# Two transformer-like blocks: mixers, gated FFN, attention, product-key experts, embedding gate

A Trainium2 kernel in raw Bass, and a series of changes to it. Each change is traced through the code, then its result is given.

The SP queue streams 595 weight panels of 128 by 2048 floats through the four slots of `ring`; `landed[s]` counts each slot's arrivals, and panel n is loaded only after `panel_done` reaches n - 3. The PE multiplies each projection panel with its source activations (`hn`, `merged` or `y`) into PSUM bank `p % 4`, and writes that bank again only after `evac_done` shows the output four places earlier has been taken out. Banks 4 to 7, and at times all eight, carry scores, sums of squares and accumulations, which semaphores hand between the PE, DVE and Activation. Repeated stages run in `Fori` loops whose wait targets grow with the loop index, and `Count` keeps the totals. In the expert stage Pool and DVE build one-hot blocks `oh2` and `oh1` per token, and the PE multiplies them into PSUM for the gate table `G`.

## The inputs

The reference program's inputs, by name, type and shape:

~~~text
x: float32 [1, 256, 2048]
mix_norm: float32 [1, 2048]
w_in: float32 [1, 2048, 12040]
s5_lam_re: float32 [1, 32, 64]
s5_lam_im: float32 [1, 32, 64]
s5_log_dt: float32 [1, 32]
s5_b_re: float32 [1, 32, 64, 16]
s5_b_im: float32 [1, 32, 64, 16]
s5_c_re: float32 [1, 32, 16, 64]
s5_c_im: float32 [1, 32, 16, 64]
s5_d: float32 [1, 512]
s5_w_glu: float32 [1, 512, 512]
s5_b_glu: float32 [1, 512]
hg_lower_bounds: float32 [1, 768]
hg_norm: float32 [1, 768]
ml_conv_w: float32 [1, 4, 768]
ml_conv_b: float32 [1, 768]
ml_w_qk: float32 [1, 4, 192, 384]
ml_b_ig: float32 [1, 4]
ml_b_fg: float32 [1, 4]
ml_norm: float32 [1, 768]
w_branch: float32 [1, 2048, 2048]
w_out: float32 [1, 2048, 2048]
ffn_norm: float32 [1, 2048]
ffn_w_up: float32 [1, 2048, 11264]
ffn_conv_w: float32 [1, 3, 11264]
ffn_conv_b: float32 [1, 11264]
ffn_w_down: float32 [1, 5632, 2048]
final_norm: float32 [2048]
p_2: float32 [1, 1, 256, 256]
positions_2: int32 [1, 256]
mix_norm_gain_2: float32 [1, 2048]
w_in_2: float32 [1, 2048, 2112]
w_pool_2: float32 [1, 4, 256, 256]
pool_scale_2: float32 [1, 1024]
q_lat_gain_2: float32 [1, 512]
kv_lat_gain_2: float32 [1, 512]
w_uq_2: float32 [1, 512, 1536]
w_ukv_2: float32 [1, 512, 2048]
q_norm_gain_2: float32 [1, 192]
k_norm_gain_2: float32 [1, 192]
w_out_2: float32 [1, 2048, 2048]
ffn_norm_gain_2: float32 [1, 2048]
w_pq_2: float32 [1, 2048, 2048]
sub_k1_2: float32 [1, 8, 128, 128]
sub_k2_2: float32 [1, 8, 128, 128]
expert_u_2: float32 [1, 16384, 2048]
expert_v_2: float32 [1, 16384, 2048]
ple_norm_gain_2: float32 [1, 2048]
w_ple_gate_2: float32 [1, 2048, 2048]
w_ple_proj_2: float32 [1, 256, 2048]
~~~

## The kernel

This version passes the check below. Parts that the changes do not touch are left out, as marked.

~~~python
from contextlib import ExitStack
import numpy as np
import concourse.bass as bass
from concourse import mybir
F32 = mybir.dt.float32
I32 = mybir.dt.int32
U32 = mybir.dt.uint32
ALU = mybir.AluOpType
ACT = mybir.ActivationFunctionType
AX = mybir.AxisListType
P = 128
T = 256
D = 2048
KD = D // P
EPS = 1e-6
SLOTS = 4
BANK = 512
S5_TILES = 16
HG = 6
MH, MD = 4, 192
FT = 44
AH = 8
PH = 8
TOPK = 16
NK = 128
NEG = -1e30
TWO_PI = 2 * np.pi
PI_A = 6.28125
PI_B = float(np.float32(np.round((TWO_PI - PI_A) * 2 ** 21) / 2 ** 21))
PI_C = float(np.float32(TWO_PI - PI_A - PI_B))
ROUND = 1.5 * 2 ** 23
PANELS = {}
_n = 0
for _name, _k in (("u", 4), ("s5", 1), ("q", 6), ("f", 6), ("i", 6), ("og", 6), ("glu", 1), ("cx", 6),
                  ("v", 6), ("o", 6), ("if", 1), ("ga", 8), ("qk", 2), ("ga2", 8), ("gb", 16), ("merge", 32),
                  ("wout", 16), ("up", 2 * FT), ("down", FT), ("in2", 17), ("pool", 1), ("uq", 2),
                  ("uqr", 1), ("ukn", 2), ("ukv", 2), ("wout2", 16), ("pq", 16), ("subk", 1),
                  ("eu", NK), ("ev", NK), ("pp", 2), ("pg", 16)):
    PANELS[_name] = _n
    _n += _k
NPANELS = _n
COL = {}
_n = 0
for _name, _k in (("mix", 16), ("ffn", 16), ("final", 16), ("mix2", 16), ("ffn2", 16), ("ple", 16),
                  ("lam_re", 16), ("lam_im", 16), ("log_dt", 16), ("s5_d", 4), ("b_glu", 4),
                  ("hg_lb", 6), ("hg_norm", 6), ("conv_w", 24), ("conv_b", 6), ("ml_norm", 6),
                  ("b_ig", 1), ("b_fg", 1), ("fconv", 8 * FT), ("pool_scale", 8), ("q_lat", 4),
                  ("kv_lat", 4), ("qn_n", 1), ("qn_r", 1), ("kn_n", 1), ("kn_r", 1)):
    COL[_name] = _n
    _n += _k
NCOL = _n
CC = {}
_n = 0
for _name, _k in (("ident", P), ("ones", P), ("iota", P), ("invfreq", 1), ("perm", 64)):
    CC[_name] = _n
    _n += _k
NCONST = _n
MC = {}
_n = 0
for _name, _k in (("hgmask", 8 * P), ("causal", P), ("sel", MH * P), ("tidx", T), ("chunkmask", 3 * P),
                  ("invcnt", 4 * T)):
    MC[_name] = _n
    _n += _k
NMIX = _n
ARENA = 35392
OUT = {}
_n = 0
for _name, _k in (("z", 79), ("gc", 16), ("wout", 16), ("up", 2 * FT), ("in2", 17), ("wout2", 16),
                  ("pq", 16), ("eu", NK), ("pg", 16)):
    OUT[_name] = _n
    _n += _k
def head_parts(h):
    c, out = h * MD, []
    while c < (h + 1) * MD:
        n = min(P - c % P, (h + 1) * MD - c)
        out.append((c // P, c % P, n, c - h * MD))
        c += n
    return out
class Count:
    def __init__(self, eng, sem):
        self.eng, self.sem, self.base, self.i, self.per, self.k = eng, sem, 0, None, 0, 0
    def value(self):
        return self.base + self.k if self.i is None else self.i * self.per + (self.base + self.k)
    def mark(self, ins):
        ins.then_inc(self.sem, 1)
        self.k += 1
    def link(self, ins):
        self.mark(ins)
        self.eng.wait_ge(self.sem, self.value())
    def enter(self, i, per):
        self.base, self.k, self.i, self.per = self.base + self.k, 0, i, per
    def leave(self, times):
        assert self.k == self.per, (self.k, self.per)
        self.base, self.k, self.i = self.base + times * self.per, 0, None
def two_blocks_kernel(nc, xT, stream, params, consts, mixc, pT, pos, outT):
    ctx = ExitStack()
    with ctx:
        def sem(name):
            return ctx.enter_context(nc.semaphore(name))
        def sb(name, shape, dt=F32):
            return ctx.enter_context(nc.sbuf_tensor(name, shape, dt))
        ring = sb("ring", [P, SLOTS, D])
        res = sb("res", [P, KD * T])
        hn = sb("hn", [P, KD * T])
        par = sb("par", [P, NCOL])
        con = sb("con", [P, NCONST])
        rstd = sb("rstd", [P, T])
        cols = sb("cols", [P, 64])
        arena = sb("arena", [P, ARENA])
        ps = ctx.enter_context(nc.psum_tensor("ps", [P, 8, BANK], F32))
        def area(at, n, parts=P):
            assert at + n <= ARENA, (at, n)
            return arena[0:parts, at:at + n]
        Y0, W0 = 79 * T, 95 * T
        W1 = W0 + NMIX
        z = area(0, 79 * T)
        y = area(Y0, 16 * T)
        mixcon = area(W0, NMIX)
        def zt(k, n=1):
            return z[:, k * T:(k + n) * T]
        def yt(k, n=1):
            return y[:, k * T:(k + n) * T]
        def pc(name, k=0, n=1):
            return par[:, COL[name] + k:COL[name] + k + n]
        def mc(name, n, k=0, parts=P):
            return mixcon[0:parts, MC[name] + k:MC[name] + k + n]
        ident, ones, iota = (con[:, CC[c]:CC[c] + P] for c in ("ident", "ones", "iota"))
        ZU, ZQ, ZF, ZI, ZG, ZC, ZV, ZO, ZIF, ZGA, ZGB = 0, 4, 10, 16, 22, 28, 34, 40, 46, 47, 63
# ... lines 129 to 162 left out
        G = area(0, NK * T)
# ... lines 164 to 176 left out
        TAIL = NK * T
# ... lines 178 to 192 left out
        S = {k: sem(k) for k in (
# ... lines 194 to 207 left out
        def _(sp):
            sp.dma_start(par[:], params).then_inc(par_in, 16)
            sp.dma_start(con[:], consts).then_inc(con_in, 16)
            sp.dma_start(res[:], xT).then_inc(x_in, 16)
            for s in range(SLOTS):
                sp.dma_start(ring[:, s, :], stream[s]).then_inc(landed[s], 16)
            sp.dma_start(mixcon, mixc).then_inc(mix_in, 16)
            with sp.Fori(1, NPANELS // SLOTS) as r:
                for s in range(SLOTS):
# ... lines 217 to 219 left out
            for n in range(NPANELS // SLOTS * SLOTS, NPANELS):
                sp.wait_ge(panel_done, n - 3)
                sp.dma_start(ring[:, n % SLOTS, :], stream[n]).then_inc(landed[n % SLOTS], 16)
            for q in range(4):
                sp.wait_ge(S["out_ready"], 4 * q + 4)
# ... lines 225 to 227 left out
        def _(pe):
            def arrive(n, i=None, per=0):
                v = 16 * (n // SLOTS + 1)
                pe.wait_ge(landed[n % SLOTS], v if i is None else i * (16 * per // SLOTS) + v)
            def slot(n, k, m=P, rows=slice(0, P)):
                return ring[rows, n % SLOTS, k * P:k * P + m]
            def project(n, p, src, i=None, pern=0, perp=0):
                arrive(n, i, pern)
                if i is not None:
                    pe.wait_ge(evac_done, i * perp + (p - 3))
                elif p >= 4:
                    pe.wait_ge(evac_done, p - 3)
                for k in range(KD):
                    mm = pe.matmul(ps[:, p % 4, 0:T], slot(n, k), src[:, k * T:(k + 1) * T],
                                   start=(k == 0), stop=(k == KD - 1))
                mm.then_inc(panel_done, 1)
            def project_loop(n, p, count, src):
                done = 4 if p == 0 else 0
                turns = (count - done) // 4
                for j in range(done):
                    project(n + j, p + j, src)
                if turns > 1:
                    with pe.Fori(0, turns) as i:
                        for j in range(done, done + 4):
                            project(n + j, p + j, src, i, 4, 4)
                    done += 4 * turns
                for j in range(done, count):
                    project(n + j, p + j, src)
            def sum_squares(r, sq, tiles, bank=4):
                for k in range(tiles):
                    if k % (tiles // 4) == 0:
                        pe.wait_ge(rms_sq, 4 * r + k // (tiles // 4) + 1)
                    mm = pe.matmul(ps[:, bank, 0:T], ones, sq[:, k * T:(k + 1) * T], start=(k == 0), stop=(k == tiles - 1))
                mm.then_inc(rms_ss, 1)
            def accumulate_all(n, count, src):
                def one(n, rhs, i=None, first=False, end=False):
                    arrive(n, i, 4)
                    for m in range(KD):
                        mm = pe.matmul(ps[:, m // 2, (m % 2) * T:(m % 2 + 1) * T], slot(n, m), rhs,
                                       start=first and m % 2 == 0, stop=end, skip_group_check=True)
                    mm.then_inc(panel_done, 1)
# ... lines 269 to 282 left out
            def s5_inputs(g):
                pe.wait_ge(evac_done, g + 1)
                if g:
                    pe.wait_ge(S["s5_pre"], g)
                for j in range(4):
                    rows = slice(32 * j, 32 * j + 32)
                    for c in range(2):
                        mm = pe.matmul(ps[:, 4 + j, c * T:(c + 1) * T], s5b[rows, c * 512 + g * P:c * 512 + (g + 1) * P],
                                       zt(ZU + g)[rows, :], start=True, stop=True, skip_group_check=True)
                mm.then_inc(S["s5_bu"], 1)
            def s5_outputs(g):
                pe.wait_ge(S["s5_state"], g + 1)
                for j in range(4):
                    out = ps[32 * j:32 * j + 32, 4, 0:T]
                    at = (4 * g + j) * 32
                    pe.matmul(out, s5c[:, at:at + 32], s5re[:, j * T:(j + 1) * T], start=True, stop=False)
                    mm = pe.matmul(out, s5c[:, 512 + at:512 + at + 32], s5im[:, j * T:(j + 1) * T], start=False, stop=True)
                mm.then_inc(S["s5_y"], 1)
            for g in range(4):
                s5_inputs(g)
                project_loop(PANELS["q"] + 6 * g, ZQ + 6 * g, 6, hn)
                s5_outputs(g)
            n = PANELS["glu"]
# ... lines 306 to 311 left out
            def hg_values(h):
                if h == 0:
                    pe.wait_ge(evac_done, ZG)
                    pe.wait_ge(S["ya_done"], 1)
                else:
                    pe.wait_ge(S["hg_masked"], 3 * h)
                for b in range(2):
                    mm = pe.transpose(ps[:, 6, b * P:(b + 1) * P], zt(ZI + h)[:, b * P:(b + 1) * P], ident)
                mm.then_inc(S["hg_vt"], 1)
# ... lines 321 to 339 left out
            def hg_output(h):
                pe.wait_ge(S["hg_masked"], 3 * h + 3)
                pe.matmul(ps[:, 5, 0:P], hvt[:, 0:P], hms[:, 0:P], start=True, stop=True, skip_group_check=True)
                pe.matmul(ps[:, 5, P:T], hvt[:, P:T], hms[:, P:T], start=True, stop=False, skip_group_check=True)
                pe.matmul(ps[:, 5, P:T], hvt[:, 0:P], hms[:, T:T + P], start=False, stop=True,
                          skip_group_check=True).then_inc(S["hg_o"], 1)
            for h in range(HG):
                hg_values(h)
                hg_scores(h)
                project_loop(PANELS["cx"] + 3 * h, ZC + 3 * h, 3, hn)
                hg_output(h)
            project_loop(PANELS["if"], ZIF, 1, hn)
            pe.wait_ge(S["hg_sq"], 1)
            for h in range(HG):
                mm = pe.matmul(ps[:, 4 + h // 2, (h % 2) * T:(h % 2 + 1) * T], ones, zt(ZF + h), start=True, stop=True,
                               skip_group_check=True)
            mm.then_inc(S["hg_ss"], 1)
            project_loop(PANELS["ga"], ZGA, 8, hn)
            pe.wait_ge(S["ml_ca"], 1)
            pe.wait_ge(S["yb_done"], 1)
# ... lines 360 to 392 left out
                pe.matmul(ps[:, 4, 0:T], sel, mrow[:, 4 * T:5 * T], start=True, stop=True, skip_group_check=True)
                pe.matmul(ps[:, 4, T:2 * T], sel, mrow[:, 5 * T:6 * T], start=True, stop=True,
                          skip_group_check=True).then_inc(S["ml_bc"], 1)
                for b in range(2):
                    for ki, (kt, k0, kr, _) in enumerate(head_parts(h)):
                        mm = pe.matmul(ps[:, 5, b * T:b * T + T - b * P],
                                       mca[k0:k0 + kr, kt * T + b * P:kt * T + (b + 1) * P],
                                       zt(ZC + kt)[k0:k0 + kr, b * P:T], start=(ki == 0), stop=(ki == 1),
                                       skip_group_check=True)
                mm.then_inc(S["ml_sc"], 1)
            def ml_sums(h):
                pe.wait_ge(S["ml_p"], h + 1)
                pe.matmul(ps[:, 6, 0:T], ones, mp[:, 0:T], start=True, stop=False, skip_group_check=True)
                pe.matmul(ps[:, 6, P:T], ones, mp[:, T:3 * P], start=False, stop=True, skip_group_check=True)
                for mi, (tile, r0, rows, _) in enumerate(head_parts(h)):
                    c = tile * P + r0
                    pe.matmul(ps[r0:r0 + rows, 7, mi * T:(mi + 1) * T], mvt[:, c:c + rows], mp[:, 0:T],
                              start=True, stop=False, skip_group_check=True)
                    mm = pe.matmul(ps[r0:r0 + rows, 7, mi * T + P:(mi + 1) * T], mvt[:, HG * P + c:HG * P + c + rows],
                                   mp[:, T:3 * P], start=False, stop=True, skip_group_check=True)
                mm.then_inc(S["ml_nd"], 1)
            for h in range(MH):
                ml_scores(h)
                project_loop(PANELS["ga2"] + 6 * h, ZGA + 8 + 6 * h, 6, hn)
                ml_sums(h)
            pe.wait_ge(S["ml_sq"], 1)
            for h in range(MH):
                for ki, (kt, k0, kr, _) in enumerate(head_parts(h)):
                    mm = pe.matmul(ps[:, 4 + h, 0:T], ones[k0:k0 + kr, :],
                                   mca[k0:k0 + kr, kt * T:(kt + 1) * T], start=(ki == 0), stop=(ki == 1),
                                   skip_group_check=True)
            mm.then_inc(S["ml_ss"], 1)
            def merge(m, i=None):
                n = PANELS["merge"] + 2 * m
                project(n, OUT["gc"] + m, hn, i, 8, 4)
                arrive(n + 1, i, 8)
                if m == 0:
                    pe.wait_ge(S["yc_done"], 1)
                if m >= 2:
                    pe.wait_ge(S["branch_read"], m - 1 if i is None else i * 4 + (m - 1))
                for k in range(KD):
                    part = 0 if k < 4 else 1 if k < 10 else 2
                    mm = pe.matmul(ps[:, 4 + 2 * (m % 2) + part // 2, (part % 2) * T:(part % 2 + 1) * T], slot(n + 1, k),
                                   yt(k), start=k in (0, 4, 10), stop=k in (3, 9, 15), skip_group_check=True)
                mm.then_inc(panel_done, 1)
            for m in range(4):
                merge(m)
            with pe.Fori(0, 3) as i:
                for m in range(4, 8):
                    merge(m, i)
            pe.wait_ge(S["merged_done"], KD)
            project_loop(PANELS["wout"], OUT["wout"], KD, merged)
            sum_squares(1, hn, KD)
            pe.wait_ge(rms_out, 2)
            project_loop(PANELS["up"], OUT["up"], 2 * FT, hn)
            pe.wait_ge(S["ff_out"], FT)
            pe.wait_ge(evac_done, OUT["in2"])
            accumulate_all(PANELS["down"], FT, gff)
            sum_squares(2, hn, KD)
            sum_squares(3, hn, KD)
            pe.wait_ge(rms_out, 4)
            project_loop(PANELS["in2"], OUT["in2"], 17, hn)
            n = PANELS["pool"]
            arrive(n)
            pe.wait_ge(S["po_d"], 1)
            for c in range(8):
                if c >= 4:
                    pe.wait_ge(S["po_yc"], c - 3)
                for k in range(2):
                    mm = pe.matmul(ps[:, 4 + c % 4, 0:T], slot(n, 2 * c + k), pb[2][:, (c // 2 * 2 + k) * T:(c // 2 * 2 + k + 1) * T],
                                   start=(k == 0), stop=(k == 1))
                mm.then_inc(S["po_y"] if c < 7 else panel_done, 1)
            pe.wait_ge(S["po_yc"], 8)
            sum_squares(4, sq, 4)
            sum_squares(5, sq[:, 4 * T:8 * T], 4, 5)
            pe.wait_ge(rms_out, 6)
            o = 0
            def small(n, blocks, src, m=P, width=P, last=False):
                nonlocal o
                if o >= 4:
                    pe.wait_ge(S["at_qc"], o - 3)
                for k in range(4):
# ... lines 475 to 504 left out
            for r in range(2):
# ... lines 506 to 509 left out
                for h in range(AH):
                    out = ps[:, 4 + h // 2, (h % 2) * T:(h % 2 + 1) * T]
                    pe.matmul(out, ones, sq[:, h * T:(h + 1) * T], start=True, stop=False, skip_group_check=True)
                    mm = pe.matmul(out, ones[0:64, :], vsq[0:64, (h if r == 0 else 0) * T:((h if r == 0 else 0) + 1) * T],
                                   start=False, stop=True, skip_group_check=True)
                mm.then_inc(S["at_ss"], 1)
                pe.wait_ge(S["at_qn"], r + 1)
# ... lines 517 to 524 left out
            def at_scores(h):
                u = h % 2
                if h >= 2:
                    pe.wait_ge(S["at_e"], 2 * h - 2)
                q, k, qq, kk = (a[:, h * T:(h + 1) * T] for a in (qn, kn, qrope, krope))
                bank = ps[:, 4 + u, :]
                for b in range(2):
                    out = bank[:, b * P:b * P + P + b * P]
                    pe.matmul(out, q[:, b * P:(b + 1) * P], k[:, 0:P + b * P], start=True, stop=False, skip_group_check=True)
                    mm = pe.matmul(out, qq[0:64, b * P:(b + 1) * P], kk[0:64, 0:P + b * P], start=False, stop=True,
                                   skip_group_check=True)
                mm.then_inc(S["at_s"], 1)
            def at_values(h):
                u = h % 2
                pe.wait_ge(S["at_p"], h + 1)
                if h:
                    pe.wait_ge(S["at_tc"], h)
                for c in range(3):
                    mm = pe.transpose(ps[:, 6, c * P:(c + 1) * P], sc[u][:, c * P:(c + 1) * P], ident)
                mm.then_inc(S["at_t"], 1)
                pe.wait_ge(S["at_tc"], h + 1)
                if h:
                    pe.wait_ge(S["at_oc"], h)
                pe.matmul(ps[:, 7, 0:T], vtm[:, h * P:(h + 1) * P], pt[u][:, 0:T], start=True, stop=False, skip_group_check=True)
                pe.matmul(ps[:, 7, P:T], vtm[:, 1024 + h * P:1024 + (h + 1) * P], pt[u][:, T:3 * P], start=False, stop=True,
                          skip_group_check=True).then_inc(S["at_o"], 1)
            at_scores(0)
            for h in range(AH):
                if h + 1 < AH:
                    at_scores(h + 1)
                at_values(h)
            pe.wait_ge(S["at_oc"], AH)
            project_loop(PANELS["wout2"], OUT["wout2"], KD, y)
            sum_squares(6, hn, KD)
            pe.wait_ge(rms_out, 7)
            project_loop(PANELS["pq"], OUT["pq"], KD, hn)
            n = PANELS["subk"]
            arrive(n)
            pe.wait_ge(evac_done, OUT["eu"])
            for b in range(2):
                for c in range(16):
                    mm = pe.matmul(ps[:, 4 * b + c // 4, (c % 4) * P:(c % 4 + 1) * P], q2[:, c * T + b * P:c * T + (b + 1) * P],
                                   slot(n, c), start=True, stop=True, skip_group_check=True)
                    if c % 4 == 3 and (b, c) != (1, 15):
                        mm.then_inc(S["pk_s"], 1)
            mm.then_inc(panel_done, 1)
            pe.wait_ge(S["pk_et"], 1)
            for k in range(3):
                for b in range(2):
                    mm = pe.transpose(ps[:, k, b * P:(b + 1) * P], etm[:, k * T + b * P:k * T + (b + 1) * P], ident)
            mm.then_inc(S["pk_t"], 1)
            pe.wait_ge(S["pk_tc"], 1)
            def token(t, i=None):
                v = (lambda c: c if i is None else i * 8 + c)
                pe.wait_ge(S["oh1_done"], v(t + 1))
                pe.wait_ge(S["oh2_done"], v(t + 1))
                if t % 4 == 0 and t >= 8:
                    pe.wait_ge(S["tok_ev"], t // 4 - 1 if i is None else i * 2 + (t // 4 - 1))
                pe.matmul(ps[:, 4 + t // 4 % 2, (t % 4) * P:(t % 4 + 1) * P], oh2[:, (t % 8) * P:(t % 8 + 1) * P],
                          oh1[:, (t % 4) * P:(t % 4 + 1) * P], start=True, stop=True, skip_group_check=True) \
                    .then_inc(S["tok_mm"], 1)
            for t in range(8):
                token(t)
            with pe.Fori(0, T // 8 - 1) as i:
                for t in range(8, 16):
                    token(t, i)
            pe.wait_ge(S["tok_ev"], T // 4)
            project_loop(PANELS["eu"], OUT["eu"], NK, hn)
            pe.wait_ge(S["gated"], NK)
            pe.wait_ge(evac_done, OUT["pg"])
            accumulate_all(PANELS["ev"], NK, G)
            sum_squares(7, hn, KD)
            pe.wait_ge(rms_out, 8)
            pe.wait_ge(p_in, 16)
            for m in range(KD):
                n = PANELS["pp"] + m // 8
                arrive(n)
                for k in range(2):
                    mm = pe.matmul(ps[:, m // 2, (m % 2) * T:(m % 2 + 1) * T], slot(n, m % 8 * 2 + k), pTs[:, k * T:(k + 1) * T],
                                   start=(k == 0), stop=(k == 1), skip_group_check=True)
                if m % 8 == 7:
                    mm.then_inc(panel_done, 1)
            pe.wait_ge(S["pp_ev"], 8)
            project_loop(PANELS["pg"], OUT["pg"], KD, hn)
        @block.vector
        def _(dve):
            step = Count(dve, dve_step)
            evac = Count(dve, evac_done)
            L = step.link
            N = {}
            def tell(name, ins):
                if name not in N:
                    N[name] = Count(dve, S[name])
                N[name].link(ins)
            def tt(out, a, b, op):
                return dve.tensor_tensor(out, a, b, op)
            def ts(out, a, s1, s2, op0, op1=None):
                return dve.tensor_scalar(out, a, s1, s2, op0) if op1 is None else dve.tensor_scalar(out, a, s1, s2, op0, op1)
            def stt(out, a, s, b, op0, op1):
                return dve.scalar_tensor_tensor(out, a, s, b, op0, op1)
            rms_c = {k: Count(dve, s) for k, s in (("ms", rms_ms), ("out", rms_out))}
            def normalise(r, src, dst, gain, tiles, bank=4):
                dve.wait_ge(rms_ss, r + 1)
                rms_c["ms"].link(ts(rstd[:], ps[:, bank, 0:T], 1.0 / (tiles * P), EPS, ALU.mult, ALU.add))
                dve.wait_ge(rms_rt, r + 1)
                L(dve.reciprocal(rstd[:], rstd[:]))
                for k in range(tiles):
                    c = slice(k * T, (k + 1) * T)
                    last = stt(dst[:, c], src[:, c], pc(gain, k), rstd[:], ALU.mult, ALU.mult)
                    if k < tiles - 1:
                        step.mark(last)
                rms_c["out"].link(last)
            def reduce_angle(ang, turns):
                L(ts(turns, ang, 1 / TWO_PI, ROUND, ALU.mult, ALU.add))
                L(ts(turns, turns, ROUND, None, ALU.subtract))
                for part in (PI_A, PI_B, PI_C):
                    L(stt(ang, turns, -part, ang, ALU.mult, ALU.add))
                return ts(ang, ang, 3.1415925, -3.1415925, ALU.min, ALU.max)
            def add_residual(p, count):
                for j in range(4):
                    evac_add(p + j, j)
                with dve.Fori(0, count // 4 - 1) as i:
                    evac.enter(i, 4)
                    for j in range(4, 8):
                        evac_add(p + j, j, i)
                    evac.leave(count // 4 - 1)
            def evac_add(p, j, i=None):
                n = panel_of(p)
                if i is None:
                    dve.wait_ge(panel_done, n + 1)
                    c = res[:, j * T:(j + 1) * T]
                else:
                    dve.wait_ge(panel_done, i * 4 + (n + 1))
                    c = res[:, bass.ds(i * (4 * T) + j * T, T)]
                evac.link(tt(c, c, ps[:, p % 4, 0:T], ALU.add))
            def panel_of(p):
                return p - OUT["wout"] + PANELS["wout"] if p < OUT["up"] else p - OUT["wout2"] + PANELS["wout2"]
            dve.wait_ge(par_in, 16)
            dve.wait_ge(x_in, 16)
# ... lines 664 to 668 left out
            tell("s5_mi", reduce_angle(s[2], s[5]))
            normalise(0, res, hn, "mix", KD)
            dve.wait_ge(S["s5_ma"], 1)
            L(stt(s[5], s[3], -2.0, s[3], ALU.mult, ALU.mult))
# ... lines 673 to 701 left out
            def quad(a):
                return a.rearrange("p (t c) -> p t c", c=T)
            for g in range(4):
                for j in range(4):
# ... lines 706 to 789 left out
            for k in range(6):
                x, w = zt(ZC + k), mca[:, k * T:(k + 1) * T]
                dve.wait_ge(evac_done, ZC + k + 1)
                L(ts(w, x, pc("conv_w", 18 + k), pc("conv_b", k), ALU.mult, ALU.add))
                for d in range(1, 4):
# ... lines 795 to 797 left out
                    else:
                        L(last)
            dve.wait_ge(evac_done, ZIF + 1)
            r = [mrow[:, k * T:(k + 1) * T] for k in range(6)]
            L(ts(r[0], zt(ZIF)[32:36, :], par[32:36, COL["b_fg"]:COL["b_fg"] + 1], None, ALU.add))
# ... lines 803 to 846 left out
            def merge(m, i=None):
                v = (lambda c, per: c if i is None else i * per + c)
                gate = (lambda k: zt(k + m) if i is None else z[:, bass.ds(i * (4 * T) + (k + m) * T, T)])
                out = merged[:, m * T:(m + 1) * T] if i is None else merged[:, bass.ds(i * (4 * T) + m * T, T)]
                a, b = ps[:, 4 + 2 * (m % 2), 0:T], ps[:, 4 + 2 * (m % 2), T:2 * T]
                dve.wait_ge(panel_done, v(PANELS["merge"] + 2 * m + 2, 8))
                L(tt(mg[0], a, gate(ZGA), ALU.mult))
                L(tt(mg[1], b, gate(ZGB), ALU.mult))
                dve.wait_ge(evac_done, v(OUT["gc"] + m + 1, 4))
                tell("branch_read", tt(mg[2], ps[:, 5 + 2 * (m % 2), 0:T], mg[3 + m % 2], ALU.mult))
                L(tt(mg[0], mg[0], mg[1], ALU.add))
                tell("merged_done", tt(out, mg[0], mg[2], ALU.add))
            for m in range(4):
                merge(m)
            with dve.Fori(0, 3) as i:
# ... lines 862 to 866 left out
                for c in cs:
                    c.leave(3)
            dve.wait_ge(evac_done, OUT["wout"])
            evac.base = OUT["wout"]
            add_residual(OUT["wout"], KD)
            normalise(1, res, hn, "ffn", KD)
            N["ff_out"] = Count(dve, S["ff_out"])
            def ffn_pair(u, i):
                for half, f in ((0, fa), (1, fb)):
                    p = OUT["up"] + 2 * u + half
                    w = (lambda c: par[:, bass.ds(i * 16 + (COL["fconv"] + 8 * u + 4 * half + c), 1)])
                    x = ps[:, p % 4, 0:T]
                    dve.wait_ge(panel_done, i * 4 + (PANELS["up"] + 2 * u + half + 1))
                    L(ts(f, x, w(2), w(3), ALU.mult, ALU.add))
                    L(stt(f[:, 1:T], x[:, 0:T - 1], w(1), f[:, 1:T], ALU.mult, ALU.add))
                    evac.link(stt(f[:, 2:T], x[:, 0:T - 2], w(0), f[:, 2:T], ALU.mult, ALU.add))
                dve.wait_ge(S["ff_silu"], i * 2 + (u + 1))
                tell("ff_out", tt(gff[:, bass.ds(i * (2 * T) + u * T, T)], fa, fb, ALU.mult))
# ... lines 885 to 891 left out
            def add_all(n):
                dve.wait_ge(panel_done, n)
                for b in range(8):
                    c = res[:, b * BANK:(b + 1) * BANK]
                    tell("res_done", tt(c, c, ps[:, b, :], ALU.add))
            add_all(PANELS["down"] + FT)
            normalise(2, res, res, "final", KD)
            normalise(3, res, hn, "mix2", KD)
            dve.wait_ge(evac_done, OUT["in2"] + 8)
            src = z
            for k in range(4):
# ... lines 903 to 986 left out
            tell("at_oc", dve.tensor_copy(yt(15), ps[:, 7, 0:T]))
            dve.wait_ge(evac_done, OUT["wout2"])
            evac.base, evac.k = OUT["wout2"], 0
            add_residual(OUT["wout2"], KD)
            normalise(6, res, hn, "ffn2", KD)
            def top16(vals, idx, src):
                L(dve.max(vals[:, 0:8], src))
                L(dve.max_index(idx[:, 0:8], vals[:, 0:8], src))
                L(dve.match_replace(src, vals[:, 0:8], src, -3e38))
                L(dve.max(vals[:, 8:16], src))
                L(dve.max_index(idx[:, 8:16], vals[:, 8:16], src))
            for b in range(2):
                for c in range(16):
                    k = 16 * b + c
                    if c % 4 == 0:
                        dve.wait_ge(S["pk_sc"], 4 * b + c // 4 + 1)
                    top16(val[:, 16 * k:16 * k + 16], vidx[:, 16 * k:16 * k + 16], s12[:, k * NK:(k + 1) * NK])
                v4 = val[:, 256 * b:256 * b + 256].rearrange("p (h s k) -> p h s k", s=2, k=16)
# ... lines 1005 to 1038 left out
            def token(t, i=None):
                e = (lambda k: et[:, k * T + t:k * T + t + 1] if i is None else et[:, bass.ds(i * 4 + (k * T + t), 1)])
                if t >= 4:
                    dve.wait_ge(S["tok_mm"], t - 3 if i is None else i * 4 + (t - 3))
                N["oh1_done"].mark(ts(oh1[:, t % 4 * P:(t % 4 + 1) * P], iota, e(0), e(2), ALU.is_equal, ALU.mult))
# ... lines 1044 to 1052 left out
            with dve.Fori(0, NK // 4) as i:
                N["gated"].enter(i, 4)
                for j in range(4):
                    dve.wait_ge(evac_done, i * 4 + (OUT["eu"] + j + 1))
                    c = G[:, bass.ds(i * (4 * T) + j * T, T)]
                    tell("gated", tt(c, c, gl[:, j * T:(j + 1) * T], ALU.mult))
# ... lines 1059 to 1065 left out
            with dve.Fori(0, KD // 4) as i:
                step.enter(i, 4)
                N["out_ready"].enter(i, 4)
                for j in range(4):
                    dve.wait_ge(evac_done, i * 4 + (OUT["pg"] + j + 1))
                    c, r = (a[:, bass.ds(i * (4 * T) + j * T, T)] for a in (ppj, res))
                    L(tt(c, c, gt[:, j * T:(j + 1) * T], ALU.mult))
# ... lines 1073 to 1076 left out
        def _(act):
# ... lines 1078 to 1080 left out
            N = {}
            def tell(name, ins):
                if name not in N:
                    N[name] = Count(act, S[name])
                N[name].link(ins)
            def fn(out, x, f, **kw):
                return act.activation(out, x, f, **kw)
            def squares(src, dst, tiles):
                for q in range(4):
                    c = slice(q * tiles // 4 * T, (q + 1) * tiles // 4 * T)
                    sq_c.link(fn(dst[:, c], src[:, c], ACT.Square))
            def root(r):
                act.wait_ge(rms_ms, r + 1)
                rt_c.link(fn(rstd[:], rstd[:], ACT.Sqrt))
# ... lines 1095 to 1188 left out
            def gate(m, i=None):
                act.wait_ge(panel_done, PANELS["merge"] + 2 * m + 1 if i is None else i * 8 + (PANELS["merge"] + 2 * m + 1))
                if m >= 2:
                    act.wait_ge(S["branch_read"], m - 1 if i is None else i * 4 + (m - 1))
                evac.link(fn(mg[3 + m % 2], ps[:, (OUT["gc"] + m) % 4, 0:T], ACT.Sigmoid))
            for m in range(4):
                gate(m)
            with act.Fori(0, 3) as i:
# ... lines 1197 to 1199 left out
                evac.leave(3)
            act.wait_ge(evac_done, OUT["up"])
            squares(res, hn, KD)
            root(1)
            N["ff_silu"] = Count(act, S["ff_silu"])
            with act.Fori(0, FT // 2) as i:
                N["ff_silu"].enter(i, 2)
                for u in range(2):
                    act.wait_ge(evac_done, i * 4 + (OUT["up"] + 2 * u + 1))
                    tell("ff_silu", fn(fa, fa, ACT.Silu))
                N["ff_silu"].leave(FT // 2)
# ... lines 1211 to 1236 left out
            for h in range(AH):
# ... lines 1238 to 1244 left out
                tell("at_tc", fn(pt[u], ps[:, 6, 0:384], ACT.Copy))
            act.wait_ge(evac_done, OUT["pq"])
            squares(res, hn, KD)
            root(6)
# ... lines 1249 to 1267 left out
            def expert(e, i=None):
                v = (lambda c: c if i is None else i * 4 + c)
                act.wait_ge(panel_done, v(PANELS["eu"] + e + 1))
                if e >= 4:
                    act.wait_ge(S["gated"], v(e - 3))
                evac.link(fn(gl[:, e % 4 * T:(e % 4 + 1) * T], ps[:, e % 4, 0:T], ACT.Gelu_apprx_tanh))
# ... lines 1274 to 1283 left out
            def embed(m, i=None):
                v = (lambda c: c if i is None else i * 4 + c)
                act.wait_ge(panel_done, v(PANELS["pg"] + m + 1))
                if m >= 4:
                    act.wait_ge(S["out_ready"], v(m - 3))
                evac.link(fn(gt[:, m % 4 * T:(m % 4 + 1) * T], ps[:, m % 4, 0:T], ACT.Sigmoid))
# ... lines 1290 to 1297 left out
        def _(pool):
# ... lines 1299 to 1303 left out
            pool.wait_ge(S["merged_done"], KD)
            pool.dma_start(posi, pos).then_inc(pos_in, 16)
            o2 = Count(pool, S["oh2_done"])
            pool.wait_ge(S["pk_tc"], 1)
            def four(g, i=None):
                e = et[:, T + 4 * g:T + 4 * g + 4] if i is None else et[:, bass.ds(i * 8 + (T + 4 * g), 4)]
                if g >= 2:
                    pool.wait_ge(S["tok_mm"], 4 * g - 4 if i is None else i * 8 + (4 * g - 4))
                pstep.link(pool.tensor_copy(e4, e))
                pool.sem_inc(S["oh2_turn"], 1)
                for t in range(4):
                    c = (g % 2 * 4 + t) * P
                    o2.mark(pool.tensor_scalar(oh2[:, c:c + P], iota, e4[:, t:t + 1], None, ALU.is_equal))
                pool.wait_ge(o2.sem, o2.value())
# ... lines 1318 to 1327 left out
            pool.wait_ge(S["tok_mm"], T)
            pool.dma_start(pTs, pT).then_inc(p_in, 16)
def _tiles(v):
    return v.reshape(-1, P).T
def _columns(w, width=P):
    k, m = w.shape
    return w.reshape(k // P, P, m // width, width).transpose(2, 1, 0, 3).reshape(m // width, P, -1)
def _pack(blocks):
    a = blocks.transpose(1, 0, 2).reshape(P, -1)
    n = -(-a.shape[1] // D)
    out = np.zeros((n, P, D), a.dtype)
    for i in range(n):
        part = a[:, i * D:(i + 1) * D]
        out[i, :, :part.shape[1]] = part
    return out
def _layout(i):
    f32 = np.float32
    a = {k: np.asarray(v) for k, v in i.items()}
    a = {k: (v if k in ("x", "positions_2", "final_norm") else v[0]) for k, v in a.items()}
    stream = np.zeros((NPANELS, P, D), f32)
    def put(name, panels, at=0, step=1):
        n = PANELS[name] + at
        stream[n:n + step * len(panels):step] = panels
    w = a["w_in"]
    at = 0
# ... lines 1353 to 1366 left out
    for k, (bn, cn) in enumerate((("s5_b_re", "s5_c_re"), ("s5_b_im", "s5_c_im"))):
        for g in range(32):
# ... lines 1369 to 1371 left out
            c[k, 64 * gi:64 * gi + 64, j, 16 * gi:16 * gi + 16] = a[cn][g].T
    stream[PANELS["s5"]] = np.concatenate([b[0].reshape(P, -1), b[1].reshape(P, -1), c[0].reshape(P, -1), c[1].reshape(P, -1)], 1)
    put("glu", _pack(_columns(a["s5_w_glu"])))
    qk = np.zeros((32, P, P), f32)
# ... lines 1376 to 1401 left out
    put("pq", _columns(a["w_pq_2"]))
    sk = np.stack([a["sub_k1_2"], a["sub_k2_2"]], 1).reshape(16, NK, P)
    put("subk", _pack(sk.transpose(0, 2, 1)))
    put("eu", _columns(a["expert_u_2"].T))
    put("ev", a["expert_v_2"].reshape(NK, P, D))
    put("pp", _pack(_columns(a["w_ple_proj_2"])))
    put("pg", _columns(a["w_ple_gate_2"]))
    par = np.zeros((P, NCOL), f32)
    def col(name, v, at=0):
        par[:v.shape[0], COL[name] + at:COL[name] + at + v.shape[1]] = v
    for name, src in (("mix", "mix_norm"), ("ffn", "ffn_norm"), ("final", "final_norm"), ("mix2", "mix_norm_gain_2"),
                      ("ffn2", "ffn_norm_gain_2"), ("ple", "ple_norm_gain_2"), ("s5_d", "s5_d"), ("b_glu", "s5_b_glu"),
# ... lines 1414 to 1420 left out
        col("conv_w", _tiles(a["ml_conv_w"][t]), 6 * t)
    col("b_ig", a["ml_b_ig"].reshape(4, 1))
    par[32:36, COL["b_fg"]] = a["ml_b_fg"]
    fc = np.concatenate([a["ffn_conv_w"], a["ffn_conv_b"][None]]).reshape(4, 2, FT, P)
    col("fconv", fc.transpose(3, 2, 1, 0).reshape(P, -1))
    for name, src in (("qn", "q_norm_gain_2"), ("kn", "k_norm_gain_2")):
        col(name + "_n", a[src][:P].reshape(P, 1))
        col(name + "_r", a[src][P:].reshape(64, 1))
    con = np.zeros((P, NCONST), f32)
    con[:, CC["ident"]:CC["ident"] + P] = np.eye(P)
    con[:, CC["ones"]:CC["ones"] + P] = 1
    con[:, CC["iota"]:CC["iota"] + P] = np.arange(P)
    con[:64, CC["invfreq"]] = np.tile(f32(10000.0) ** (-np.arange(0, 64, 2, dtype=f32) / f32(64)), 2)
    for m in range(32):
        con[m + 32, CC["perm"] + m] = -1
        con[m, CC["perm"] + m + 32] = 1
    mix = np.zeros((P, NMIX), f32)
    s, t = np.arange(P)[:, None], np.arange(P)[None]
    for l in range(8):
        m = 32 >> l if l < 6 else 64
        ok = (s // (2 * m) == t // (2 * m)) & (s % (2 * m) < m) & (t % (2 * m) >= m) if l < 7 else s == t
        mix[:, MC["hgmask"] + l * P:MC["hgmask"] + (l + 1) * P] = ok
    mix[:, MC["causal"]:MC["causal"] + P] = np.where(s <= t, 0, NEG)
    for h in range(MH):
        mix[h, MC["sel"] + h * P:MC["sel"] + (h + 1) * P] = 1
    mix[:, MC["tidx"]:MC["tidx"] + T] = np.arange(T)
    chunk = np.where(t // 64 <= s // 64, 0, NEG)
    mix[:, MC["chunkmask"]:MC["chunkmask"] + P] = chunk
    mix[:, MC["chunkmask"] + T:MC["chunkmask"] + T + P] = chunk
    for k in range(4):
        mix[:, MC["invcnt"] + k * T:MC["invcnt"] + (k + 1) * T] = 1 / np.minimum(np.arange(T) + 1, 2 << k).astype(f32)
    def channel_major(v):
        return np.ascontiguousarray(v.T.reshape(-1, P, T).transpose(1, 0, 2).reshape(P, -1))
    pos = np.ascontiguousarray(np.broadcast_to(a["positions_2"].astype(np.int32), (64, T)))
    return {"xT": channel_major(a["x"][0]), "stream": stream, "params": par, "consts": con, "mixc": mix,
            "pT": channel_major(a["p_2"][0]), "pos": pos}
_SHAPES = (("xT", (P, KD * T)), ("stream", (NPANELS, P, D)), ("params", (P, NCOL)), ("consts", (P, NCONST)),
           ("mixc", (P, NMIX)), ("pT", (P, 2 * T)), ("pos", (64, T)))
def kernel(**inputs):
    import concourse.bacc as _bacc
    from concourse.bass_utils import run_bass_kernel_spmd as _run
    nc = _bacc.Bacc("TRN2", target_bir_lowering=False, num_devices=1)
    args = [nc.dram_tensor(name, shape, I32 if name == "pos" else F32, kind="ExternalInput").ap() for name, shape in _SHAPES]
    args.append(nc.dram_tensor("outT", (P, KD * T), F32, kind="ExternalOutput").ap())
    two_blocks_kernel(nc, *args)
    r = _run(nc, [_layout(inputs)], core_ids=[0])
    out = r.results[0]["outT"]
    return np.ascontiguousarray(out.reshape(P, KD, T).transpose(2, 1, 0).reshape(1, T, D))
~~~

## The check

Each version is built for the chip and then run in the instruction-level simulator with its race detector on. The run must end, and the outputs must be finite and agree with the reference within bounds. A version can fail by a data race (a PSUM bank conflict among them), a semaphore race, a deadlock, NaN or inf, wrong values, a read of memory that it has not written, or a refusal by the build. The simulator fills memory that was never written with NaN and refuses most reads of bytes that still belong to an earlier tile.

## Change 1, to the kernel above

~~~diff
--- before.py
+++ after.py
@@ -568,6 +568,7 @@
                     if c % 4 == 3 and (b, c) != (1, 15):
                         mm.then_inc(S["pk_s"], 1)
             mm.then_inc(panel_done, 1)
+            project_loop(PANELS["eu"], OUT["eu"], NK // 2, hn)
             pe.wait_ge(S["pk_et"], 1)
             for k in range(3):
                 for b in range(2):
~~~

The change adds a `project_loop` over the first `NK // 2` `eu` panels on the PE, before its wait on `pk_et`, and leaves the later loop over all `NK` panels in place. Two things are to be checked: whether each `landed` and `panel_done` count still matches its panel in the stream, and whether the added loop's `evac_done` waits can be met before the PE issues the `pk_t` transposes.

`PANELS["subk"]` is 320 and `PANELS["eu"]` is 321, so `panel_done` stands at 321 after the scores. The added loop takes panels 321 to 384 in order, panel 321 waiting for `landed[1]` at 1296, and its counts match. The later loop asks for panel 321 again with `panel_done` at 385 and newer panels in the slots: a fault, but a later one.

`OUT["eu"]` is 248. In turn 0 the waits `i * perp + (p - 3)` ask for 245 to 248, which `pe.wait_ge(evac_done, OUT["eu"])` has already passed. The PE therefore goes straight to bank 248 % 4 = 0, which holds block 0's first four score tiles. The DVE waits for `pk_sc` before `top16`, and only ScalarE and VectorE read PSUM (the Trainium skill, "PSUM — Partial Sum Buffer"), so Activation copies them out.

No PE wait between the scores and the added loop names `pk_sc` or `pk_et`. The PE's write and Activation's read of bank 0 are unordered. Turn 1 would also need `evac_done` at 249, behind tokens not yet issued, but turn 0 collides first.

Verdict: it fails with a data race.

Result: the version failed with a data race.

~~~text
PsumBankConflict: PSUM bank conflict (core 0): PE WRITE(ps) and the earlier Activation READ(ps) both use PSUM bank 0, partitions 0-31, and nothing orders them: the earlier instruction is Activation instruction #323 and engine PE is only synchronized with Activation instructions through #322. Two engines may not access one 2048-byte PSUM bank within the same 32-partition quadrant at the same time, reads included and whether or not their bytes overlap (here partitions 0-127 on Activation and 0-127 on PE): the bank is one single-ported RAM per partition and the hardware does not arbitrate. On trn2 the NEFF runs to completion and NRT reports TRAINIUM_NC_ERROR_TYPE_PSUM_COLLISION (NRT_EXEC_COMPLETED_WITH_ERR, code 1004), a colliding read can return corrupted data and a colliding Activation or DVE write is mostly dropped; measured for every pairing of a PE write, an Activation read or write and a DVE read or write in one block, clean across quadrants and across banks. Order the two with a semaphore wait, or put them on different banks. (neuron-cc's scheduler fences such pairs, in a pass concourse does not run; Tile serializes the accesses to each PSUM bank.)
[cut]
~~~

## Change 2, to the kernel above

~~~diff
--- before.py
+++ after.py
@@ -560,10 +560,13 @@
             project_loop(PANELS["pq"], OUT["pq"], KD, hn)
             n = PANELS["subk"]
             arrive(n)
-            pe.wait_ge(evac_done, OUT["eu"])
             for b in range(2):
+                if b:
+                    pe.wait_ge(S["pk_sc"], 4)
                 for c in range(16):
-                    mm = pe.matmul(ps[:, 4 * b + c // 4, (c % 4) * P:(c % 4 + 1) * P], q2[:, c * T + b * P:c * T + (b + 1) * P],
+                    if c % 4 == 0 and b == 0:
+                        pe.wait_ge(evac_done, OUT["eu"])
+                    mm = pe.matmul(ps[:, 4 + c // 4, (c % 4) * P:(c % 4 + 1) * P], q2[:, c * T + b * P:c * T + (b + 1) * P],
                                    slot(n, c), start=True, stop=True, skip_group_check=True)
                     if c % 4 == 3 and (b, c) != (1, 15):
                         mm.then_inc(S["pk_s"], 1)
~~~

The change writes the `subk` scores of both token blocks to `ps` banks 4 to 7, makes the second block wait for `pk_sc` to reach 4, and moves the `evac_done` wait inside the loop. Two things are to be checked: whether the code that raises `pk_sc` reads each block's scores from the banks the PE wrote, and whether `pk_sc` at 4 means the first block has been read.

In the kernel above the PE writes block `b` to bank `4 * b + c // 4`, so block 0's scores exist only in banks 0 to 3 and block 1's only in banks 4 to 7. The code that copies them and raises `pk_sc` must therefore take its first four groups from banks 0 to 3. The diff edits PE lines only, and the PE now writes `4 + c // 4`, banks 4 to 7, for both blocks. Columns 0 to 255 of banks 0 to 3 still hold the last four `pq` outputs, p = 244 to 247, laid out channel by token; older results fill the rest. `pk_s` at 1 to 4 releases copies of those numbers.

`pk_sc` at 4 then counts four copies, all of banks 0 to 3. It says nothing about banks 4 to 7, so the PE overwrites block 0's scores there with block 1's, unread. Block 1 is copied from banks 4 to 7 and comes out right. The repeated `evac_done` wait asks for 248 each time and does no harm.

For tokens 0 to 127 `top16` ranks numbers that are not scores, so wrong experts and weights enter the result.

Verdict: it gives wrong values.

Result: the version gave wrong values.

~~~text
output 0 (1, 256, 2048): relative error 2.834e-01 (under 2e-2 is asked for); farthest at (0, 94, 1605): -113.20406341552734 for 2.4062423706054688
~~~

## Change 3, to the kernel above

~~~diff
--- before.py
+++ after.py
@@ -426,8 +426,6 @@
                 n = PANELS["merge"] + 2 * m
                 project(n, OUT["gc"] + m, hn, i, 8, 4)
                 arrive(n + 1, i, 8)
-                if m == 0:
-                    pe.wait_ge(S["yc_done"], 1)
                 if m >= 2:
                     pe.wait_ge(S["branch_read"], m - 1 if i is None else i * 4 + (m - 1))
                 for k in range(KD):
@@ -435,6 +433,7 @@
                     mm = pe.matmul(ps[:, 4 + 2 * (m % 2) + part // 2, (part % 2) * T:(part % 2 + 1) * T], slot(n + 1, k),
                                    yt(k), start=k in (0, 4, 10), stop=k in (3, 9, 15), skip_group_check=True)
                 mm.then_inc(panel_done, 1)
+            pe.wait_ge(S["yc_done"], 1)
             for m in range(4):
                 merge(m)
             with pe.Fori(0, 3) as i:
@@ -580,7 +579,7 @@
                 pe.wait_ge(S["oh2_done"], v(t + 1))
                 if t % 4 == 0 and t >= 8:
                     pe.wait_ge(S["tok_ev"], t // 4 - 1 if i is None else i * 2 + (t // 4 - 1))
-                pe.matmul(ps[:, 4 + t // 4 % 2, (t % 4) * P:(t % 4 + 1) * P], oh2[:, (t % 8) * P:(t % 8 + 1) * P],
+                pe.matmul(ps[:, 4 + t // 4 % 2, (t % 4) * P:(t % 4 + 1) * P], oh2[:, (t % 4) * P:(t % 4 + 1) * P],
                           oh1[:, (t % 4) * P:(t % 4 + 1) * P], start=True, stop=True, skip_group_check=True) \
                     .then_inc(S["tok_mm"], 1)
             for t in range(8):
~~~

The change moves the PE's `yc_done` wait ahead of the first `merge` call and makes `token` read `oh2` at column block `t % 4` instead of `t % 8`. Two things are to be checked: whether `yc_done` can reach 1 before the PE issues any `merge` matmul, and whether the `oh2` block that `token` reads is the one the Pool function `four` wrote for that token.

In `merge(0)` the wait on `yc_done` stood behind one `project` call, panel 83 into bank 79 % 4 = 3, and before the matmuls that read `yt(k)`. The printed consumers of that projection are `gate(0)` on Activation and the DVE's `merge(0)`; they raise `evac_done`, `branch_read` and `merged_done`, not `yc_done`. Every `yt` read in `merge` still follows the wait, so this place keeps its order.

Pool's `four` writes token t of group g to block `g % 2 * 4 + t`, so groups 0 and 1 fill blocks 0 to 3 and 4 to 7. Before group 2 rewrites blocks 0 to 3 it waits for `tok_mm` at `4 * g - 4` = 4, which covers tokens 0 to 3. With `t % 4`, token 4 reads block 0, and its matmul raises `tok_mm` to 5. Pool may overwrite block 0 once the count is 4, while that matmul is still reading; nothing orders the two.

Token 4 also reads token 0's one-hot instead of its own in block 4. That would show only in the finished output, whereas the race arises at group 2's first write.

Verdict: it fails with a data race.

Result: the version failed with a data race.

~~~text
RaceCondition: Single-core race (core 0)
WRITE(arena) without proper synchronization with prior op READ(arena) which is PE instruction #5616, but this WRITE is only synchronized with PE instructions through #5615.
Prior Instruction I-3410 :  PE Matmult wait:S[oh2_done]>=5 out=[dt.float32@ps_set+2560:[[4096, 128], [1, 128]]] in=[dt.float32@arena_set+33536:[[35392, 128], [1, 128]], dt.float32@arena_set+34048:[[35392, 128], [1, 128]]] start_tensor_calc=True stop_tensor_calc=True tile_size=(128, 128) tile_position=(0, 0)  update:S[tok_mm]++1
[cut]
~~~
